# A change to a kernel

A Trainium2 kernel in raw Bass. Each change is traced through the code before it is run; then its result is given, and at the end why.

## The inputs

From the reference program:

~~~python
D_MODEL = 1024
BATCH = 1
SEQ = 512
DEPTH = 1
CHUNK = 64
EPS = 1e-6
NEG = -1e30
SWA_HEADS = 8
SWA_KV_HEADS = 2
SWA_HEAD_DIM = 64
SWA_WINDOW = 128
SWA_WINDOW_CHUNKS = SWA_WINDOW // CHUNK
MLA_HEADS = 8
MLA_Q_RANK = 256
MLA_KV_RANK = 128
MLA_NOPE_DIM = 64
MLA_ROPE_DIM = 32
MLA_V_DIM = 64
MLA_Q_BLOCK = 128
ROPE_THETA = 10000.0
SWA_Q_COLS = SWA_HEADS * SWA_HEAD_DIM
SWA_KV_COLS = SWA_KV_HEADS * SWA_HEAD_DIM
IN_COLS = SWA_Q_COLS + 2 * SWA_KV_COLS + MLA_Q_RANK + MLA_KV_RANK + MLA_ROPE_DIM
D_MIX = SWA_HEADS * SWA_HEAD_DIM + MLA_HEADS * MLA_V_DIM
PEER_HEADS = 8
PEER_N_KEYS = 128
PEER_N_EXPERTS = PEER_N_KEYS * PEER_N_KEYS
PEER_KEY_DIM = 128
PEER_TOPK = 16
PEER_TOKEN_BLOCK = 128
kernel_name = "hybrid_swa_mla_peer_adaln_block"
_drawn_inputs = setup_inputs
def setup_inputs(seed: int = 0) -> dict:
    key = jax.random.key(seed)
    ks = jax.random.split(key, 24)
    f32 = jnp.float32
    L = DEPTH
    def nrm(k, shape, scale):
        return jax.random.normal(k, shape, f32) * scale
    def gain(k, shape):
        return 1.0 + 0.05 * jax.random.normal(k, shape, f32)
    x = jax.random.normal(ks[0], (BATCH, SEQ, D_MODEL), f32)
    c = jax.random.normal(ks[1], (BATCH, D_MODEL), f32)
    positions = (jnp.arange(SEQ, dtype=jnp.int32)[None, :]
                 + jax.random.randint(ks[2], (BATCH, 1), 0, 1024, dtype=jnp.int32))
    return {
        'x': x,
        'c': c,
        'positions': positions,
        'w_ada': nrm(ks[3], (L, D_MODEL, 6 * D_MODEL), 0.5 * D_MODEL ** -0.5),
        'b_ada': nrm(ks[4], (L, 6 * D_MODEL), 0.02),
        'norm1_g': gain(ks[5], (L, D_MODEL)),
        'norm2_g': gain(ks[6], (L, D_MODEL)),
        'w_in': nrm(ks[7], (L, D_MODEL, IN_COLS), D_MODEL ** -0.5),
        'swa_q_norm': gain(ks[8], (L, SWA_HEAD_DIM)),
        'swa_k_norm': gain(ks[9], (L, SWA_HEAD_DIM)),
        'swa_sinks': nrm(ks[10], (L, SWA_HEADS), 1.0),
        'mla_q_a_norm': gain(ks[11], (L, MLA_Q_RANK)),
        'mla_kv_a_norm': gain(ks[12], (L, MLA_KV_RANK)),
        'mla_w_uq': nrm(ks[13], (L, MLA_Q_RANK, MLA_HEADS * (MLA_NOPE_DIM + MLA_ROPE_DIM)), MLA_Q_RANK ** -0.5),
        'mla_w_ukv': nrm(ks[14], (L, MLA_KV_RANK, MLA_HEADS * (MLA_NOPE_DIM + MLA_V_DIM)), MLA_KV_RANK ** -0.5),
        'mla_q_norm': gain(ks[15], (L, MLA_NOPE_DIM + MLA_ROPE_DIM)),
        'mla_k_norm': gain(ks[16], (L, MLA_NOPE_DIM + MLA_ROPE_DIM)),
        'w_out': nrm(ks[17], (L, D_MIX, D_MODEL), D_MIX ** -0.5),
        'peer_w_query': nrm(ks[18], (L, D_MODEL, PEER_HEADS * PEER_KEY_DIM), D_MODEL ** -0.5),
        'peer_sub_keys': nrm(ks[19], (L, PEER_HEADS, 2, PEER_N_KEYS, PEER_KEY_DIM // 2), (PEER_KEY_DIM // 2) ** -0.5),
        'peer_u': nrm(ks[20], (L, PEER_N_EXPERTS, D_MODEL), D_MODEL ** -0.5),
        'peer_v': nrm(ks[21], (L, PEER_N_EXPERTS, D_MODEL), PEER_HEADS ** -0.5),
    }
def setup_inputs(seed=0):
    import zlib
    import numpy as np
    out = dict(_drawn_inputs(seed))
    spreads = {}
    factors = {'norm1_g': 4.591,
     'swa_q_norm': 6.842,
     'swa_k_norm': 7.026,
     'mla_q_a_norm': 8.0,
     'mla_kv_a_norm': 4.289,
     'mla_q_norm': 8.0,
     'mla_k_norm': 8.0,
     'norm2_g': 5.47}
    for name, (base, spread) in spreads.items():
        noise = np.random.default_rng([zlib.crc32(name.encode()), seed]).standard_normal(out[name].shape)
        drawn = base * np.exp(spread * noise) if base else spread * noise
        out[name] = __import__('jax').numpy.asarray(drawn.astype(out[name].dtype))
    for name, factor in factors.items():
        out[name] = (out[name] * factor).astype(out[name].dtype)
    return out
~~~

## The kernel

This version passes the check below. Parts that the changes do not touch are left out, as marked.

~~~python
import concourse.bass as bass
from concourse import mybir
from concourse.alu_op_type import AluOpType as ALU
from contextlib import ExitStack
F32 = mybir.dt.float32
F32R = mybir.dt.float32r
I32 = mybir.dt.int32
U32 = mybir.dt.uint32
ACT = mybir.ActivationFunctionType
X = mybir.AxisListType.X
P = 128
D = 1024
T = 512
KD = D // P
TT = T // P
# ... lines 16 to 29 left out
PH, NK, KTOP, PD = 8, 128, 16, 64
NT = NK
# ... lines 32 to 45 stand in the diff
PW = 260
PI2_A, PI2_B, PI2_C = 6.28125, 0.0019350051879882812, 3.019916050e-07
# ... lines 48 to 50 left out
def build(nc, xT, c, positions, position_cols, w_ada, b_ada, norm1_g, norm2_g, w_in, swa_q_norm, swa_k_norm,
# ... lines 52 to 54 left out
    with ctx:
        def sem(name):
            return ctx.enter_context(nc.semaphore(name))
        BASE = 16512
        END = 229344
        def region(start, entries):
            out, at = [], start
            for name, shape, dt in entries:
                size = 4
                for s in shape[1:]:
                    size *= s
                out.append(nc.alloc_sbuf_tensor_at(name, shape, dt, offset=at))
                at += (size + 31) // 32 * 32
            assert at <= END, (name, at - END)
            return out, at
        (res, ident, ones, iota, cT, b_cols, ada, g1, g2, gs, eps, spent, rms2), at0 = region(BASE, [
            ("res", [P, KD, T], F32),
            ("ident", [P, P], F32), ("ones", [P, P], F32), ("iota", [P, P], F32),
            ("cT", [P, KD], F32), ("b_cols", [P, 6 * KD], F32), ("ada", [P, 6 * KD], F32),
            ("g1", [P, KD], F32), ("g2", [P, KD], F32), ("gs", [P, KD], F32), ("eps", [P, 1], F32), ("spent", [P, 3], F32), ("rms2", [P, TT], F32)])
        ring, at1 = region(at0, [(f"ring{i}", [P, KD, CH], F32) for i in range(3)])
        (hT,), at2 = region(at1, [("hT", [P, KD, T], F32)])
        (oT,), _ = region(at1, [("oT", [P, KD, T], F32)])
        (m_late,), _ = region(at0, [("m_late", [P, 2, 2 * MH, QK], F32)])
        (wlo0, whi0, wlo2), _ = region(at0, [("wlo0", [P, KD, CH], F32R), ("whi0", [P, KD, CH], F32R), ("wlo2", [P, KD, CH], F32R)])
        (oTlo,), _ = region(at1, [("oTlo", [P, KD, T], F32R)])
# ... lines 81 to 104 left out
        ang = kvm_flat[:, 1024:1024 + TT * 32].rearrange("p (t s f) -> p t s f", t=TT, s=2)
        turns = kvm_flat[:, 1280:1280 + TT * 32].rearrange("p (t s f) -> p t s f", t=TT, s=2)
# ... lines 107 to 113 stand in the diff
        (y_more,), _ = region(at2, [("y_more", [P, D], F32)])
        (h2T,), at_h = region(at3, [("h2T", [P, KD, T], F32)])
        (skT, rstd2), at_h = region(at_h, [("skT", [P, PH, NK], F32), ("rstd2", [P, T], F32)])
        (whi1,), _ = region(at_h, [("whi1", [P, KD, CH], F32R)])
        (oThi,), _ = region(at2, [("oThi", [P, KD, T], F32R)])
        (sout0, sout1), at_h = region(at_h, [("sout0", [P, 2 * PH, NK], F32), ("sout1", [P, 2 * PH, NK], F32)])
        (sout2,), _ = region(at0, [("sout2", [P, 2 * PH, NK], F32)])
        sout = (None, sout1, sout0, sout2)
        (accs_late,), at_a = region(at_h, [("accs_late", [P, 2, CH], F32)])
        (s, sv, six, ab, best, bi, bia, qr, IJW, eW, eS), at_t = region(at3, [
            ("s", [P, 2 * PH, NK], F32), ("sv", [P, 2, PH, KTOP], F32), ("six", [P, 2, PH, KTOP], U32),
# ... lines 125 to 131 stand in the diff
        assert at_q <= at_t
        (wS, E, Ef, E2, wg, aa, cc, spread), at_t = region(at_t, [
            ("wS", [P, P], F32), ("E", [P, SLOTS], U32), ("Ef", [P, SLOTS], F32), ("E2", [P, SU - SLOTS], U32),
# ... lines 135 to 137 left out
        raw, at4 = region(at4, [(f"raw{b}", [P, D], F32) for b in range(3)])
        hi, at4 = region(at4, [(f"hi{b}", [P, D], F32R) for b in range(3)])
        lo, at4 = region(at4, [(f"lo{b}", [P, D], F32R) for b in range(3)])
        act_out, at4 = region(at4, [(f"act_out{b}", [P, TD], F32) for b in range(2)])
        rows, at4 = region(at4, [(f"rows{b}", [P, D], F32) for b in range(3)])
        row_res, _ = region(BASE, [(f"row_res{b}", [P, D], F32) for b in range(4)])
        x_part = rows[0]
# ... lines 145 to 156 stand in the diff
        sixf = ps[:, 1, 0:2 * SLOTS].rearrange("p (a h k) -> p a h k", a=2, h=PH)
# ... lines 158 to 164 stand in the diff
        keys = nc.dram_tensor("keys", (TT, P, 2 * PH * NK), F32).ap()
# ... lines 166 to 244 left out
        w_ready = sem("w_ready")
        oh_used = sem("oh_used")
        g_sb = sem("g_sb")
        g_out = sem("g_out")
# ... lines 249 to 254 left out
        x_cols = sem("x_cols")
        x_tok_ready = sem("x_tok_ready")
        e_ready = sem("e_ready")
# ... lines 258 to 263 stand in the diff
        row_in = [sem(f"row_in{b}") for b in range(NROWS)]
        row_used = sem("row_used")
        aa_gelu = sem("aa_gelu")
        cc_ready = sem("cc_ready")
# ... lines 268 to 273 stand in the diff
        a_out = [sem(f"a_out{b}") for b in range(2)]
        gate_in = [sem(f"gate_in{b}") for b in range(2)]
        act_back = [sem(f"act_back{b}") for b in range(4)]
        c_mul = sem("c_mul")
        c_hi = sem("c_hi")
        c_lo = sem("c_lo")
# ... lines 280 to 339 left out
            return slice(half * HT, (half + 1) * HT)
# ... lines 341 to 373 stand in the diff
            return of[:, :, ND * P:T]
        def gathered_more(of):
            return of[:, :, TD:ND * P].unsqueeze(3).to_broadcast([P, KD, XT, XR])
        block = ctx.enter_context(nc.Block())
        @block.sync
        def _(sp):
            def load_chunk(n):
# ... lines 381 to 383 left out
                _, w, j, cols = chunks[n]
# ... lines 385 to 397 left out
            sp.wait_ge(mix_ps, NMIX)
# ... lines 399 to 405 stand in the diff
                sp.dma_start(raw[m % 3][:], src).then_inc(t_in[m % 3], 16)
# ... lines 407 to 415 left out
            for p in range(1, TT):
# ... lines 417 to 433 stand in the diff
                    if m == (6 if p == 1 else build_at[p - 1] + 3):
                        sp.wait_ge(s_free, p)
                        sp.wait_ge(s_out[p], 16)
                        sp.dma_start(s[:].rearrange("p a n -> p (a n)"), keys[p]).then_inc(s_in, 16)
# ... lines 438 to 453 stand in the diff
            for n in range(NT):
# ... lines 455 to 459 left out
            sp.wait_ge(row_used, 2 * SU - 5)
            sp.dma_start(res[:, KD // 2:KD, :], x1[:, KD // 2:KD, :]).then_inc(x1_in[0], 16)
            sp.wait_ge(row_used, 2 * SU)
# ... lines 463 to 468 left out
        def _(pool):
# ... lines 470 to 477 left out
            def sum_squares(out, squares, ready, done, count):
                for k in range(1, count):
                    pool.wait_ge(ready, k + 1)
                    if k > 1:
                        pool.wait_ge(done, k - 1)
                    nc.gpsimd.tensor_tensor(out, squares[:, 0, :] if k == 1 else out, squares[:, k, :], ALU.add).then_inc(done, 1)
# ... lines 484 to 493 left out
            def low_u(m):
                pool.wait_ge(t_hi, m + 1)
                nc.gpsimd.tensor_tensor(lo[m % 3][:], raw[m % 3][:], hi[m % 3][:].bitcast(F32), ALU.subtract).then_inc(u_lo, 1)
            def gather(g):
# ... lines 498 to 505 left out
                table, slot_ = (u_rows, g) if g < SU else (v_rows, g - SU)
                at = E[:, slot_:slot_ + 1] if slot_ < SLOTS else E2[:, slot_ - SLOTS:slot_ - SLOTS + 1]
                nc.gpsimd.indirect_dma_start(rows[g % NROWS], None, table,
# ... lines 509 to 515 stand in the diff
                    g += 1
            while g < 2 * SU:
# ... lines 518 to 520 left out
        def _(act):
            steps = [0]
            def settled(ins):
                steps[0] += 1
                ins.then_inc(act_step, 1)
                act.wait_ge(act_step, steps[0])
            act.sem_inc(gelu_done, 1)
            act.sem_inc(g_sb, 2)
# ... lines 529 to 549 left out
            nc.scalar.activation(rstd1, ps[:, 6, :], ACT.Sqrt, bias=eps[:], scale=1.0 / D).then_inc(sd1, 1)
            for j in direct:
                act.wait_ge(ada_row, direct.index(j) + 1)
                nc.scalar.activation(ada_rows(j)[:, 0:row_cols(j)], row_ps(j)[:, 0:row_cols(j)], ACT.Copy).then_inc(ada_row_sb, 1)
# ... lines 554 to 561 left out
            def copy_z(n, tt):
# ... lines 563 to 569 left out
                nc.scalar.activation(dst, src, ACT.Copy).then_inc(z_sb, 1)
# ... lines 571 to 591 left out
            for tt in range(TT):
                act.wait_ge(zt_ps, tt + 1)
                nc.scalar.activation(kcT[:, :, tt * P:(tt + 1) * P], ps[:, tt, :].rearrange("p (g t) -> p g t", g=4),
                                     ACT.Copy).then_inc(zt_sb, 1)
            def copy_projections(tt):
# ... lines 597 to 599 left out
                nc.scalar.activation(mq[:, 512:768], ps[:, 1, 0:256], ACT.Copy).then_inc(up_sb, 1)
                act.wait_ge(up_ps, 2 * tt + 2)
                nc.scalar.activation(kvm[:, tt, :], ps[:, 2:4, :].rearrange("p a b -> p (a b)"), ACT.Copy).then_inc(up_sb, 1)
# ... lines 603 to 615 left out
            def copy_queries(tt):
                act.wait_ge(zq_ps, tt + 1)
                nc.scalar.activation(qTs[:, :, tt * P:(tt + 1) * P], ps[:, tt, :].rearrange("p (g t) -> p g t", g=SG),
                                     ACT.Copy).then_inc(zq_sb, 1)
# ... lines 620 to 660 left out
            def exponentials(u):
                kind, b, _, _ = units[u]
# ... lines 663 to 674 left out
            def copy_pt(u):
                kind, b, _, _ = units[u]
# ... lines 677 to 680 left out
                nc.scalar.activation(pt[:, u % 3, slots_, :], ps[:, 4 + u % 2, :].rearrange("p (s q) -> p s q", q=P)[:, slots_, :],
                                     ACT.Copy).then_inc(pt_sb, 1)
# ... lines 683 to 689 left out
            for u in range(NU):
# ... lines 691 to 702 left out
                if 24 <= u < 24 + KD // 2:
                    nc.scalar.activation(oThi[:, u - 24, :], oT[:, u - 24, :], ACT.Copy).then_inc(o_hi, 1)
            def high_w(key):
                n = place[key]
                act.wait_ge(chunk_in[slot[n][0]], 16 * (slot[n][1] + 1))
                nc.scalar.activation(parts[key][0][:], chunk(n), ACT.Copy).then_inc(w_hi, 1)
            act.wait_ge(o_sb, NU)
            for k in range(KD // 2, KD):
                nc.scalar.activation(oThi[:, k, :], oT[:, k, :], ACT.Copy).then_inc(o_hi, 1)
# ... lines 712 to 723 left out
            def root_half(half):
                act.wait_ge(ms2, half + 1)
                cols = slice(2 * half, 2 * half + 2)
                nc.scalar.activation(rms2[:, cols], ps[:, 5, cols], ACT.Sqrt, bias=eps[:], scale=1.0 / D).then_inc(sd2, 1)
# ... lines 728 to 743 left out
            def high(m):
# ... lines 745 to 749 left out
                nc.scalar.activation(hi[m % 3][:], raw[m % 3][:], ACT.Copy).then_inc(t_hi, 1)
            for h in range(PH):
                act.wait_ge(qp_ps, h + 1)
                nc.scalar.activation(qpT[:, h, :], ps[:, h % 4, :], ACT.Copy).then_inc(qp_sb, 1)
# ... lines 754 to 769 left out
            def gelu(n):
                act.wait_ge(a_ps, n + 1)
                act.wait_ge(a_out[n % 2], 16 * (n // 2 + 1))
# ... lines 773 to 791 stand in the diff
                nc.scalar.activation(eW[:], eW[:], ACT.Exp).then_inc(best_exp, 1)
            def high_c(n):
# ... lines 794 to 820 stand in the diff
                    if n == search_at[p] + (9 if p == 0 else 14):
                        weights(p)
            high_c(2)
# ... lines 824 to 829 stand in the diff
        def _(pe):
# ... lines 831 to 833 left out
            def modulation(j):
                order = prepared.index(j)
                pe.wait_ge(acc_done, order + 1)
                for q in range(CH // P):
                    col = j * (CH // P) + q
# ... lines 839 to 859 left out
            pe.sem_inc(oh_used, 2)
# ... lines 861 to 971 left out
            def transposes(u):
                kind, b, _, _ = units[u]
# ... lines 974 to 982 left out
            def values(u):
                kind, b, sub, j0 = units[u]
                pe.wait_ge(pt_sb, u + 1)
                if u >= 2:
                    pe.wait_ge(o_sb, u - 1)
                tiles = key_tiles(kind, b)
                for slot, j, _, kb in pt_slots(kind, b):
                    half = j
                    v = z[:, kb, Z_V + half * SD:Z_V + (half + 1) * SD]
                    last = nc.tensor.matmul(ps[64 * half:64 * half + 64, out_bank(u), 0:P], v, pt[:, u % 3, slot, :],
                                            start=(kb == tiles[0]), stop=(kb == tiles[-1]))
                last.then_inc(o_ps, 1)
# ... lines 995 to 1029 left out
            def product4(key, hi_of, lo_of, hi_ready, lo_ready, w_count, done):
# ... lines 1031 to 1039 left out
                for j in range(4):
                    for k in range(KD):
                        last = nc.tensor.matmul(ps[:, j, :], wlo[:, k, j * P:(j + 1) * P], hi_of(k), start=False, stop=(k == KD - 1))
                    last.then_inc(done, 1)
# ... lines 1044 to 1115 left out
            for h in range(4, PH):
# ... lines 1117 to 1119 left out
                product(ps[:, h % 4, :], ("query", 1), (h % 4) * P, lambda k: h2hi[:, k, :], lambda k: h2lo[:, k, :]).then_inc(qp_ps, 1)
                if h in (4, 6):
                    modulation({4: 10, 6: 11}[h])
            pe.wait_ge(qp_ps, PH)
# ... lines 1124 to 1143 left out
            def turn_tokens(part, done):
                pe.wait_ge(x_cols, done)
                if done == 1:
                    pe.wait_ge(s_copied, TT)
                else:
                    pe.wait_ge(row_used, SLOTS)
                for k in range(KD):
                    cols = slice(k * P, (k + 1) * P)
# ... lines 1152 to 1158 stand in the diff
                    cols = slice(k * P, (k + 1) * P)
                    nc.tensor.matmul(out, hi[n % 3][:, cols], dense(h2hi, k), start=(k == 0), stop=False)
# ... lines 1161 to 1168 stand in the diff
                for t in range(HB):
                    last = nc.tensor.matmul(ps[:, 2 + half, t * P:(t + 1) * P], ohJ[half][:, t, :], ohW[half][:, t, :],
                                            start=True, stop=True)
                last.then_inc(oh_used, 1)
            def turn_slots(p):
                pe.wait_ge(ijw_ready, p)
                for f in range(3):
                    last = nc.tensor.transpose(ps[:, 6, f * P:(f + 1) * P], IJW[:, f, :, :], ident[:])
# ... lines 1177 to 1193 stand in the diff
                pe.wait_ge(v_lo, n + 1)
                pe.wait_ge(c_lo, n + 1)
                if n == 0:
                    pe.wait_ge(g_sb, NGROUPS + 2)
                for d in (1, 2, 3, 6, 7, 4, 5, 0) if n == 0 else range(KD):
                    if n == 0 and d == 7:
                        pe.wait_ge(gelu_done, NT + 1)
                    if n == 0 and d == 4:
                        pe.wait_ge(row_used, SU)
# ... lines 1203 to 1213 left out
            pe.wait_ge(c_lo, NT)
            for d in D_LAST:
# ... lines 1216 to 1222 left out
                if d == D_LAST[0]:
                    pe.wait_ge(row_used, 2 * SU)
                    pe.wait_ge(spread_ready, 1)
                nc.tensor.transpose(ps[:, d, ND * P:T], y_tok[:, cols], ident[:])
                nc.tensor.matmul(ps[:, d, TD:ND * P], y_more[:, cols], spread[:], start=True, stop=True).then_inc(y_ps, 1)
        @block.vector
        def _(dve):
            steps = [0]
            def settled(ins):
                steps[0] += 1
                ins.then_inc(dve_step, 1)
                dve.wait_ge(dve_step, steps[0])
            tt_ = nc.vector.tensor_tensor
# ... lines 1236 to 1328 left out
            nc.vector.tensor_scalar(rz[:, :, SH:10], ss[:, :, SH:10], 1.0 / SD, EPS, ALU.mult, ALU.add).then_inc(z_var, 1)
# ... lines 1330 to 1340 left out
            def sum_queries(tt):
                dve.wait_ge(zq_stat, tt + 1)
                nc.vector.tensor_reduce(ss[:, tt, 0:SH], zsq_q.rearrange("p (h d) -> p h d", d=SD), X, ALU.add).then_inc(zq_summed, 1)
# ... lines 1344 to 1395 left out
            def bias_and_max(u):
# ... lines 1397 to 1409 left out
                else:
                    settled(nc.vector.memset(ps[0:64, u % 3, b * P + 64:(b + 1) * P], NEG))
                    nc.vector.tensor_reduce(nm[:, u % 4, 0:1], ps[:, u % 3, 0:nk], X, ALU.max, negate=True).then_inc(biased, 1)
            def scale_probs(u):
                kind, b, _, _ = units[u]
# ... lines 1415 to 1443 left out
            def low_w(key, count):
                dve.wait_ge(w_hi, count)
                whi, wlo = parts[key]
                tt_(wlo[:], chunk(place[key]), whi[:].bitcast(F32), ALU.subtract).then_inc(w_split, 1)
# ... lines 1448 to 1451 left out
            for k in range(KD):
                dve.wait_ge(o_hi, k + 1)
                tt_(oTlo[:, k, :], oT[:, k, :], oThi[:, k, :].bitcast(F32), ALU.subtract).then_inc(o_split, 1)
# ... lines 1455 to 1457 left out
            for m in range(KD - 2):
                dve.wait_ge(mix_ps, m + 1)
                nc.vector.scalar_tensor_tensor(out=res[:, m, :], in0=ps[:, m % 4, :], scalar=ada[:, 2 * KD + m:2 * KD + m + 1],
                                               in1=res[:, m, :], op0=ALU.mult, op1=ALU.add).then_inc(x1_ready, 1)
                if m == 4:
                    modulate(7)
            def add_mix(i):
                m, half, bank = LAST_MIX[i]
                dve.wait_ge(mix_ps, KD - 2 + i + 1)
                nc.vector.scalar_tensor_tensor(out=res[:, m, half_of(half)], in0=ps[:, bank, half_of(half)],
                                               scalar=ada[:, 2 * KD + m:2 * KD + m + 1],
                                               in1=res[:, m, half_of(half)], op0=ALU.mult, op1=ALU.add).then_inc(x1_ready, 1)
            def low_w_half(key, count, half):
                dve.wait_ge(w_hi, count)
# ... lines 1472 to 1484 left out
            def low_h2(half, k):
                dve.wait_ge(h2_hi, half * KD + k + 1)
                nc.vector.scalar_tensor_tensor(out=h2lo[:, k, half_of(half)], in0=h2T[:, k, half_of(half)],
                                               scalar=ada[:, 3 * KD + k:3 * KD + k + 1],
                                               in1=h2hi[:, k, half_of(half)].bitcast(F32), op0=ALU.add, op1=ALU.subtract).then_inc(h2_split, 1)
# ... lines 1490 to 1534 left out
            def row_dot(g):
                if g == SLOTS:
                    dve.wait_ge(x_tok_ready, 2)
                dve.wait_ge(row_in[g % NROWS], 16 * (g // NROWS + 1))
                row = rows[g % NROWS]
                nc.vector.scalar_tensor_tensor(out=row, in0=row, scalar=1.0, in1=x_tok, op0=ALU.mult, op1=ALU.mult,
                                               accum_out=aa[:, g:g + 1]).then_inc(row_used, 1)
            def search(p, pause):
# ... lines 1543 to 1553 left out
                if p == 0:
                    dve.wait_ge(key_ps, TT)
# ... lines 1556 to 1563 stand in the diff
                settled(nc.vector.tensor_copy(first_ps, sv[:, 0, :, :]))
                tt_(cand[:, :, 0:half * KTOP].rearrange("p h (i j) -> p h i j", j=KTOP),
                    first_ps[:, :, 0:half].unsqueeze(3).to_broadcast([P, PH, half, KTOP]),
# ... lines 1567 to 1569 left out
                tt_(eW[:], best[:], best[:, :, 0:1].to_broadcast([P, PH, KTOP]), ALU.subtract).then_inc(best_ready, 1)
# ... lines 1571 to 1575 left out
                settled(nc.vector.scalar_tensor_tensor(out=past_ps, in0=qr[:, 0, :, :], scalar=float(half),
                                                       in1=qr_ps, op0=ALU.is_ge, op1=ALU.mult))
                tt_(ab[:, 0, :, :], qr[:, 0, :, :], past_ps, ALU.add)
# ... lines 1579 to 1591 stand in the diff
                settled(nc.vector.reciprocal(eR, eS[:]))
# ... lines 1593 to 1600 stand in the diff
                    .then_inc(eq_ready, 1)
                tt_(ohJ[half][:], each, ps[:, 6, P + col:P + col + HB].unsqueeze(2).to_broadcast([P, HB, P]), ALU.is_equal)\
                    .then_inc(oh_ready, 1)
            tt_(x_part[:].rearrange("p (k c) -> p k c", k=KD), gathered(h2hi).bitcast(F32), gathered(h2lo).bitcast(F32), ALU.add)\
                .then_inc(x_cols, 1)
            settled(search(0, lambda: None))
            def expert_numbers():
                return nc.vector.scalar_tensor_tensor(out=Ef[:].rearrange("p (h k) -> p h k", h=PH), in0=IJW[:, 0, :, :], scalar=float(NK),
                                                      in1=IJW[:, 1, :, :], op0=ALU.mult, op1=ALU.add)
            settled(expert_numbers())
            nc.vector.tensor_copy(E[:], Ef[:]).then_inc(e_ready, 1)
# ... lines 1612 to 1620 stand in the diff
                pauses = 0
                def pause():
                    nonlocal pauses
                    fill((pauses + 1) * FILL[p] // PAUSES - pauses * FILL[p] // PAUSES)
# ... lines 1625 to 1656 stand in the diff
                tt_(lo[m % 3][:], raw[m % 3][:], hi[m % 3][:].bitcast(F32), ALU.subtract).then_inc(v_lo, 1)
            def row_sum(n):
# ... lines 1659 to 1666 left out
                else:
# ... lines 1668 to 1678 stand in the diff
            weigh(0)
# ... lines 1680 to 1696 left out
            for i, d in enumerate(D_LAST):
# ... lines 1698 to 1700 left out
                nc.vector.scalar_tensor_tensor(out=res[:, d, :], in0=ps[:, d, :], scalar=ada[:, 5 * KD + d:5 * KD + d + 1],
                                               in1=res[:, d, :], op0=ALU.mult, op1=ALU.add).then_inc(y_sb, 1)
def kernel(**inputs):
# ... lines 1704 to 1709 left out
    sent = {
# ... lines 1711 to 1728 left out
    sent = {n: np.ascontiguousarray(v) for n, v in sent.items()}
# ... lines 1730 to 1736 left out
~~~

## The check

Each version is built for the chip and then run in the instruction-level simulator with its race detector on. The run must end, and the outputs must be finite and agree with the reference within bounds. A version can fail by a data race, a semaphore race, a deadlock, NaN or inf, wrong values, a read of memory that it has not written, or a refusal by the build. The simulator fills memory that was never written with NaN and refuses most reads of bytes that still belong to an earlier tile.

## Change 1, to the kernel above

~~~diff
--- before.py
+++ after.py
@@ -32,14 +32,14 @@
 HB = 4
 CH = 512
 DOT_BANKS = (7, 0)
-TORD = (3, 0, 1, 2)
+TORD = (3, 2, 0, 1)
 ND = TT - 1
 XT = 32
 XR = P // XT
 TD = ND * P - XT
 SLOTS = PH * KTOP
 SU = SLOTS + SLOTS // XR
-S0, SEARCH, BUILD, GP, GB = 9, 15, P // (2 * HB), 16, 4
+S0, SEARCH, GP, GB = 11, 17, 16, 4
 NROWS = 7
 NC = KTOP // 2 * (KTOP + 1)
 MASKED = 1e33
@@ -107,7 +107,9 @@
         spare = [qkT[:].rearrange("p a t -> p (a t)")[:, 4096:8192].rearrange("p (k n) -> p k n", k=KD),
                  qkc[:].rearrange("p a g t -> p (a g t)").rearrange("p (k n) -> p k n", k=KD)]
         rstd1 = pb[:].rearrange("p a j k -> p (a j k)")[:, 0:T]
+        (stage_few,), _ = region(at0, [("stage_few", [P, NT, P - XT], F32)])
         (stage,), at_c = region(at0, [("stage", [P, NT, P], F32)])
+        stages = {p: stage_few if TORD[p] == ND - 1 else stage for p in range(1, TT)}
         assert at_c == at2
         (qpT,), _ = region(at1, [("qpT", [P, PH, T], F32)])
         (h2hi, h2lo), at3 = region(at2, [("h2hi", [P, KD, T], F32R), ("h2lo", [P, KD, T], F32R)])
@@ -125,7 +127,7 @@
             ("ab", [P, 2, PH, KTOP], F32), ("best", [P, PH, KTOP], F32), ("bi", [P, PH, KTOP], U32),
             ("bia", [P, 2, PH, KTOP], U32), ("qr", [P, 2, PH, KTOP], F32), ("IJW", [P, 3, PH, KTOP], F32),
             ("eW", [P, PH, KTOP], F32), ("eS", [P, PH], F32)])
-        (eq,), at_q = region(at_t, [("eq", [P, KTOP, 2, PH, KTOP], F32)])
+        (eq,), at_q = region(at_t, [("eq", [P, 2, PH, KTOP, KTOP], F32)])
         (cand, eqI), at_t = region(at_t, [("cand", [P, PH, NC], F32), ("eqI", [P, 2, HB, P], F32)])
         ohJ, at_t = region(at_t, [(f"ohJ{b}", [P, HB, P], F32) for b in range(2)])
         ohW, at_t = region(at_t, [(f"ohW{b}", [P, HB, P], F32) for b in range(2)])
@@ -145,12 +147,13 @@
         rows = [t[:] for t in rows + row_res]
         (late,), at_l = region(END - KD * CH * 4, [("late", [P, KD, CH], F32)])
         spare.append(late[:])
-        gate, at5 = region(at3, [(f"gate{b}", [P, ND - 1, GB, P], F32) for b in range(2)])
-        act_in, at5 = region(at5, [(f"act_in{b}", [P, TD], F32) for b in range(4)])
-        cf, at5 = region(at5, [(f"cf{b}", [P, TD], F32) for b in range(2)])
+        gate, at5 = region(at3, [(f"gate{b}", [P, ND, GB, P], F32) for b in range(2)])
+        act_in, at5 = region(at5, [(f"act_in{b}", [P, ND * P], F32) for b in range(4)])
+        cf, at5 = region(at5, [(f"cf{b}", [P, ND * P], F32) for b in range(2)])
         chi, at5 = region(at5, [(f"chi{b}", [P, TD], F32R) for b in range(4)])
         clo, at5 = region(at5, [(f"clo{b}", [P, TD], F32R) for b in range(4)])
-        (y_tok,), at5 = region(at5, [("y_tok", [P, D], F32)])
+        (y_tok,), at_y = region(at_t, [("y_tok", [P, D], F32)])
+        assert at_y <= at_a
         assert at5 <= at_t - 2 * SLOTS * 4 - 4 * (3 * SU + 2 * XT)
         ps = ctx.enter_context(nc.psum_tensor("ps", [P, 8, 512], F32))
         ada_ps = ps[:, 7, 0:6 * KD]
@@ -158,7 +161,7 @@
         first_ps = ps[:, 2, 0:SLOTS].rearrange("p (h k) -> p h k", h=PH)
         qr_ps, past_ps = (ps[:, 2, a * SLOTS:(a + 1) * SLOTS].rearrange("p (h k) -> p h k", h=PH) for a in (1, 2))
         eR = ps[:, 2, 3 * SLOTS:3 * SLOTS + PH]
-        gates = nc.dram_tensor("gates", (ND - 1, P, NT, P), F32).ap()
+        gates = {p: nc.dram_tensor(f"gates{p}", (P, NT, stages[p].shape[2]), F32).ap() for p in range(1, TT - 1)}
         gelus = nc.dram_tensor("gelus", (NT, P, TD), F32).ap()
         x1 = nc.dram_tensor("x1", (P, KD, T), F32).ap()
         more = nc.dram_tensor("more", (2, XT, SLOTS), F32).ap()
@@ -258,6 +261,7 @@
         x1_out = sem("x1_out")
         x1_in = [sem(f"x1_in{b}") for b in range(2)]
         more_ready = sem("more_ready")
+        resident = sem("resident")
         more_out = sem("more_out")
         more_in = sem("more_in")
         spread_ready = sem("spread_ready")
@@ -268,6 +272,7 @@
         t_in = [sem(f"t_in{b}") for b in range(3)]
         t_hi = sem("t_hi")
         u_lo = sem("u_lo")
+        own_lo = sem("own_lo")
         v_lo = sem("v_lo")
         a_ps = sem("a_ps")
         gelu_done = sem("gelu_done")
@@ -341,33 +346,55 @@
         z_order = (1, 2, 0)
         def z_bank(q):
             return q % 6 if q < 2 * TT else 6
-        build_at = {p: S0 + (p - 1) * (SEARCH + BUILD) + SEARCH for p in range(1, TT)}
-        search_at = {p: build_at[p] - SEARCH for p in range(1, TT)}
-        search_at[0] = 0
-        steps_of = {p: BUILD if p < TT - 1 else BUILD - XT // (2 * HB) for p in range(1, TT)}
-        tail_at = build_at[TT - 1] + steps_of[TT - 1]
-        building = {build_at[p] + i: (p, i) for p in range(1, TT) for i in range(steps_of[p])}
-        FILL, PAUSES, LAST = {1: 9, 2: 10, 3: 10}, 15, NT - 4
-        MORE_TILES = NT - 4 - (tail_at + 2)
-        def products(i):
-            return 3 if i % 4 == 3 else 2
+        groups_of = {p: (P - XT if TORD[p] == ND - 1 else P) // HB for p in range(1, TT)}
+        GROUPS_A_TILE = {p: 2 if p < TT - 1 else 1 for p in range(1, TT)}
+        first_group = {p: sum(groups_of[e] for e in range(1, p)) for p in range(1, TT + 1)}
+        search_at, build_at = {0: 0}, {}
+        for p in range(1, TT):
+            search_at[p] = S0 if p == 1 else build_at[p - 1] + groups_of[p - 1] // GROUPS_A_TILE[p - 1]
+            build_at[p] = search_at[p] + SEARCH
+        building = {}
+        for p in range(1, TT):
+            for quad in range(groups_of[p]):
+                building.setdefault(build_at[p] + quad // GROUPS_A_TILE[p], (p, []))[1].append(quad)
+        tail_at = build_at[TT - 1] + groups_of[TT - 1] // GROUPS_A_TILE[TT - 1]
+        assert tail_at < NT - 4
+        FILL, PAUSES, LAST = {1: 10, 2: 12, 3: 12}, 15, NT - 4
+        turn_at = build_at[TT - 1] + 15
+        rows_at, done = {}, FILL[1]
+        for n in sorted(building):
+            p = building[n][0]
+            if n == build_at[p] and p > 1:
+                done += FILL[p]
+            if p < TT - 1:
+                rows_at[n] = 3 if (n - build_at[p]) % 4 == 3 else 2
+            elif n == turn_at - 1:
+                rows_at[n] = SLOTS - done
+            else:
+                rows_at[n] = 0 if n == turn_at else min(2, SU - done)
+            done += rows_at[n]
+            assert n != turn_at or done == SLOTS
+        assert done == SU
         row_step = []
         for p in range(1, TT):
-            row_step += [search_at[p] + 2 + j * (SEARCH - 2) // FILL[p] for j in range(FILL[p])]
-            row_step += [build_at[p] + i for i in range(steps_of[p]) for _ in range(products(i))]
-        assert len(row_step) >= SLOTS
+            row_step += [search_at[p] + 2 + j * PAUSES // FILL[p] for j in range(FILL[p])]
+            row_step += [n for n in sorted(building) if building[n][0] == p for _ in range(rows_at[n])]
         sums_at = [j * LAST // SU for j in range(SU)]
-        more_at = tail_at + 2 + MORE_TILES
-        row_step = row_step[:SLOTS] + [tail_at + 2 + j * MORE_TILES // (SU - SLOTS) for j in range(SU - SLOTS)] + \
-            [NT + n for n in sums_at]
+        more_at = tail_at + 3
+        row_step += [NT + n for n in sums_at]
         assert len(row_step) == 2 * SU
+        own_low = list(range(build_at[TT - 1] + 3, tail_at, 3))
+        def low_done(m):
+            mine = sum(o <= m for o in own_low)
+            return (own_lo, mine) if m in own_low else (u_lo, m + 1 - mine)
         D_LAST = tuple(range(KD // 2, KD)) + tuple(range(KD // 2))
         assert [(2 * SU - j) % NROWS for j in (7, 6)] == [5, 6]
         x_tok = ps[:, 4:6, :].rearrange("p a c -> p (a c)")
         v_rows = v_tiles.rearrange("n p d -> (n p) d")
-        def group(p, i, half):
-            return (p - 1) * 2 * BUILD + 2 * i + half
-        NGROUPS = 2 * sum(steps_of.values())
+        def group(p, c):
+            return first_group[p] + c
+        NGROUPS = first_group[TT]
+        assert all(g % 2 == 0 for g in first_group.values())
         def dense(of, k):
             return of[:, k, 0:TD]
         def gathered(of):
@@ -399,7 +426,7 @@
             sp.dma_start(skT[:], sub_keys).then_inc(sk_in, 16)
             def load_tile(m):
                 if 3 <= m < NT + 3:
-                    sp.wait_ge(u_lo, m - 2)
+                    sp.wait_ge(*low_done(m - 3))
                 elif m >= NT + 3:
                     sp.wait_ge(v_lo, m - NT - 2)
                 src = u_tiles[m] if m < NT else v_tiles[m - NT]
@@ -417,17 +444,18 @@
                 sp.wait_ge(s_copied, p + 1)
                 sp.dma_start(keys[p], sout[p][:].rearrange("p a n -> p (a n)")).then_inc(s_out[p], 16)
             def send_gates(p, part):
-                sp.wait_ge(g_sb, p * 2 * BUILD + 2)
+                sp.wait_ge(g_sb, first_group[p + 1] + 2)
                 part_ = slice(part * (NT // GP), (part + 1) * (NT // GP))
-                sp.dma_start(gates[p - 1, :, part_, :], stage[:, part_, :]).then_inc(g_out, 16)
+                sp.dma_start(gates[p][:, part_, :], stages[p][:, part_, :]).then_inc(g_out, 16)
             def load_weights(n):
                 if n >= 4:
                     sp.wait_ge(c_mul, n - 3)
                 if n % GB == 0:
                     b = n // GB
-                    sp.dma_start(gate[b % 2][:], gates[:, :, n:n + GB, :].rearrange("a p i t -> p a i t")).then_inc(gate_in[b % 2], 16)
+                    for p in range(1, TT - 1):
+                        sp.dma_start(gate[b % 2][:, TORD[p], :, 0:stages[p].shape[2]], gates[p][:, n:n + GB, :]).then_inc(gate_in[b % 2], 16)
                 sp.wait_ge(a_out[n % 2], 16 * (n // 2 + 2))
-                sp.dma_start(act_in[n % 4][:], gelus[n]).then_inc(act_back[n % 4], 16)
+                sp.dma_start(act_in[n % 4][:, 0:TD], gelus[n]).then_inc(act_back[n % 4], 16)
             for m in range(6, NT + 2):
                 load_tile(m)
                 for p in range(1, TT):
@@ -438,16 +466,16 @@
                 for p in range(2, TT):
                     if 0 <= m - 4 - search_at[p] < GP:
                         send_gates(p - 1, m - 4 - search_at[p])
-                if m == build_at[TT - 1] + 6:
+                if m == build_at[1] + 6:
                     sp.wait_ge(more_ready, 1)
                     sp.dma_start(more[0], Ef[P - XT:P, :]).then_inc(more_out, 16)
                     sp.dma_start(more[1], IJW[P - XT:P, 2, :, :].rearrange("p h k -> p (h k)")).then_inc(more_out, 16)
-                if m == build_at[TT - 1] + 8:
+                if m == build_at[1] + 8:
                     sp.wait_ge(more_out, 32)
                     sp.dma_start(E2[:].bitcast(F32), more[0].rearrange("t (r k) -> (t r) k", r=XR)).then_inc(more_in, 16)
                     sp.dma_start(wg[:, SLOTS:SU], more[1].rearrange("t (r k) -> (t r) k", r=XR)).then_inc(more_in, 16)
-                if m == tail_at + 4:
-                    sp.wait_ge(oh_used, NGROUPS + 2)
+                if m == tail_at:
+                    sp.wait_ge(w_ready, TT - 1)
                     sp.wait_ge(g_out, 16 * GP * (ND - 1))
                     for n in range(4):
                         load_weights(n)
@@ -509,7 +537,8 @@
                                              bass.IndirectOffsetOnAxis(ap=at, axis=0)).then_inc(row_in[g % NROWS], 16)
             g = 0
             for m in range(NT):
-                low_u(m)
+                if m not in own_low:
+                    low_u(m)
                 most = g + (1 if m < build_at[1] else 3)
                 while g < min(2 * SU, most) and (row_step[g - NROWS] <= m - 2 if g >= NROWS else m >= S0 + 3 + g):
                     gather(g)
@@ -773,19 +802,21 @@
                 nc.scalar.activation(act_out[n % 2][:], ps[:, DOT_BANKS[n % 2], 0:TD], ACT.Gelu).then_inc(gelu_done, 1)
                 act.wait_ge(gelu_done, n + 3)
                 act.dma_start(gelus[n], act_out[n % 2][:]).then_inc(a_out[n % 2], 16)
-            def weigh_one_hot(p, i, half):
-                q = group(p, i, half)
-                if q == group(p, 0, 0):
+            def weigh_one_hot(p, c):
+                q = group(p, c)
+                half = q % 2
+                if c == 0:
                     act.wait_ge(w_ready, p)
                 act.wait_ge(eq_ready, q + 1)
                 for t in range(HB):
-                    col = (2 * i + half) * HB + t
+                    col = c * HB + t
                     last = nc.scalar.activation(ohW[half][:, t, :], eqI[:, half, t, :], ACT.Copy, scale=wS[:, col:col + 1])
                 last.then_inc(ohw_ready, 1)
-            def copy_gates(p, i, half):
-                q, col = group(p, i, half), (2 * i + half) * HB
+            def copy_gates(p, c):
+                q, col = group(p, c), c * HB
+                half = q % 2
                 act.wait_ge(oh_used, q + 3)
-                nc.scalar.activation(stage[:, :, col:col + HB],
+                nc.scalar.activation(stages[p][:, :, col:col + HB],
                                      ps[:, 2 + half, :].rearrange("p (t i) -> p i t", t=HB), ACT.Copy).then_inc(g_sb, 1)
             def weights(p):
                 act.wait_ge(best_ready, p + 1)
@@ -794,27 +825,34 @@
                 act.wait_ge(c_mul, n + 1)
                 if n >= 4:
                     act.wait_ge(y_ps, n - 3)
-                nc.scalar.activation(chi[n % 4][:], cf[n % 2][:], ACT.Copy).then_inc(c_hi, 1)
+                nc.scalar.activation(chi[n % 4][:], cf[n % 2][:, 0:TD], ACT.Copy).then_inc(c_hi, 1)
+            def copy_resident(b):
+                if b >= 2:
+                    act.wait_ge(c_mul, GB * (b - 1))
+                nc.scalar.activation(gate[b % 2][:, TORD[TT - 1], :, :], stage[:, b * GB:(b + 1) * GB, :], ACT.Copy).then_inc(resident, 1)
             for n in range(NT):
                 if n >= 1:
                     high(n + 2)
                 if n in building:
-                    p, i = building[n]
-                    for half in range(2):
-                        weigh_one_hot(p, i, half)
+                    p, cs = building[n]
+                    for c in cs:
+                        weigh_one_hot(p, c)
                     gelu(n)
-                    if i == 0 and p == 1:
+                    if n == build_at[p] and p == 1:
                         act.wait_ge(s_out[1], 16)
                         act.wait_ge(s_out[3], 16)
-                    if i == 0 and p >= 2:
+                    if n == build_at[p] and p >= 2:
                         act.wait_ge(g_out, 16 * GP * (p - 1))
-                    for half in range(2):
-                        copy_gates(p, i, half)
+                    for c in cs:
+                        copy_gates(p, c)
                     continue
                 if n == more_at:
                     act.wait_ge(row_used, SU)
                     nc.scalar.activation(ps[:, 1, 0:SU], aa[:], ACT.Gelu).then_inc(aa_gelu, 1)
                 gelu(n)
+                if n == tail_at:
+                    copy_resident(0)
+                    copy_resident(1)
                 if n >= NT - 2:
                     high_c(n - (NT - 2))
                 for p in range(TT):
@@ -824,6 +862,8 @@
             for n in range(NT):
                 if n + 2 < NT:
                     high(NT + n + 2)
+                if n >= 4 and n % GB == 3 and n + 5 < NT:
+                    copy_resident((n + 5) // GB)
                 if n + 3 < NT:
                     high_c(n + 3)
         @block.tensor
@@ -1152,7 +1192,7 @@
                     last = nc.tensor.transpose(x_tok[:, cols], part[:, cols], ident[:])
                 last.then_inc(x_tok_ready, 1)
             def dot(n):
-                pe.wait_ge(u_lo, n + 1)
+                pe.wait_ge(*low_done(n))
                 pe.wait_ge(gelu_done, n + 1)
                 out = ps[:, DOT_BANKS[n % 2], 0:TD]
                 for k in range(KD):
@@ -1161,8 +1201,9 @@
                     nc.tensor.matmul(out, hi[n % 3][:, cols], dense(h2lo, k), start=False, stop=False)
                     last = nc.tensor.matmul(out, lo[n % 3][:, cols], dense(h2hi, k), start=False, stop=(k == KD - 1))
                 last.then_inc(a_ps, 1)
-            def token_gates(p, i, half):
-                q = group(p, i, half)
+            def token_gates(p, c):
+                q = group(p, c)
+                half = q % 2
                 pe.wait_ge(oh_ready, q + 1)
                 pe.wait_ge(ohw_ready, q + 1)
                 pe.wait_ge(g_sb, q + 1)
@@ -1177,17 +1218,17 @@
                 last.then_inc(ijw_ps, 1)
             for n in range(NT):
                 if n in building:
-                    p, i = building[n]
-                    if i == 0:
+                    p, cs = building[n]
+                    if n == build_at[p]:
                         turn_slots(p)
+                    if n == turn_at:
+                        turn_tokens(y_tok, 2)
                     dot(n)
-                    for half in range(2):
-                        token_gates(p, i, half)
+                    for c in cs:
+                        token_gates(p, c)
                 else:
                     if n == 4:
                         turn_tokens(x_part, 1)
-                    if n == tail_at + 1:
-                        turn_tokens(y_tok, 2)
                     dot(n)
             def mix(n):
                 m = NT + n
@@ -1556,8 +1597,8 @@
                     for sent in range(1, TT):
                         dve.wait_ge(s_out[sent], 16)
                 if p >= 2:
-                    dve.wait_ge(oh_used, group(p - 1, steps_of[p - 1], 0) + 2)
-                    dve.wait_ge(g_sb, group(p - 1, steps_of[p - 1], 0) + 2)
+                    dve.wait_ge(oh_used, first_group[p] + 2)
+                    dve.wait_ge(g_sb, first_group[p] + 2)
                 nc.vector.tensor_copy(sixf, six[:])
                 half = KTOP // 2
                 second = sv[:, 1, :, :]
@@ -1579,13 +1620,15 @@
                 settled(tt_(ab[:, 1, :, :], qr[:, 1, :, :], past_ps, ALU.subtract))
                 for j in range(KTOP):
                     last = nc.vector.scalar_tensor_tensor(
-                        out=eq[:, j, :, :, :], in0=ab[:], scalar=float(j),
+                        out=eq[:, :, :, :, j], in0=ab[:], scalar=float(j),
                         in1=sixf[:, :, :, j].unsqueeze(3).to_broadcast([P, 2, PH, KTOP]),
                         op0=ALU.is_equal, op1=ALU.mult)
                     if j % 6 == 5:
                         pause()
                 settled(last)
-                settled(nc.vector.tensor_reduce(IJW[:, 0:2, :, :], eq[:].rearrange("p j a h k -> p a h k j"), X, ALU.add))
+                if p == 2:
+                    dve.wait_ge(more_out, 32)
+                settled(nc.vector.tensor_reduce(IJW[:, 0:2, :, :], eq[:], X, ALU.add))
                 pause()
                 dve.wait_ge(best_exp, p + 1)
                 settled(nc.vector.tensor_reduce(eS[:], eW[:], X, ALU.add))
@@ -1593,8 +1636,9 @@
                 pause()
                 out = wg[:, 0:SLOTS].rearrange("p (h k) -> p h k", h=PH) if p == 0 else IJW[:, 2, :, :]
                 return tt_(out, eW[:], eR.unsqueeze(2).to_broadcast([P, PH, KTOP]), ALU.mult)
-            def one_hot(p, i, half):
-                q, col = group(p, i, half), (2 * i + half) * HB
+            def one_hot(p, c):
+                q, col = group(p, c), c * HB
+                half = q % 2
                 dve.wait_ge(oh_used, q + 1)
                 each = iota[:].unsqueeze(1).to_broadcast([P, HB, P])
                 tt_(eqI[:, half, :, :], each, ps[:, 6, col:col + HB].unsqueeze(2).to_broadcast([P, HB, P]), ALU.is_equal)\
@@ -1612,9 +1656,12 @@
             settled(nc.vector.memset(aa[:], 0.0))
             nc.vector.tensor_reduce(spread[:], ident[:].rearrange("p (t r) -> p t r", r=XR), X, ALU.add).then_inc(spread_ready, 1)
             g = 0
+            def low_u(m):
+                dve.wait_ge(t_hi, m + 1)
+                tt_(lo[m % 3][:], raw[m % 3][:], hi[m % 3][:].bitcast(F32), ALU.subtract).then_inc(own_lo, 1)
             def fill(count):
                 nonlocal g
-                for _ in range(min(count, SLOTS - g)):
+                for _ in range(count):
                     row_dot(g)
                     g += 1
             for p in range(1, TT):
@@ -1625,32 +1672,38 @@
                     pauses += 1
                 search(p, pause).then_inc(ijw_ready, 1)
                 assert pauses == PAUSES
-                if p == TT - 1:
-                    settled(expert_numbers())
-                    nc.vector.tensor_copy(Ef[:].bitcast(U32), Ef[:]).then_inc(more_ready, 1)
                 dve.wait_ge(ijw_ps, p)
                 nc.vector.tensor_copy(wS[:], ps[:, 6, 2 * P:3 * P]).then_inc(w_ready, 1)
-                for i in range(steps_of[p]):
-                    for half in range(2):
-                        one_hot(p, i, half)
-                    fill(products(i))
-            assert g == SLOTS
+                for n in sorted(building):
+                    if building[n][0] != p:
+                        continue
+                    for c in building[n][1]:
+                        one_hot(p, c)
+                    if n == build_at[1]:
+                        settled(expert_numbers())
+                        nc.vector.tensor_copy(Ef[:].bitcast(U32), Ef[:]).then_inc(more_ready, 1)
+                    if n + 1 in own_low:
+                        low_u(n + 1)
+                    if n == turn_at - 3:
+                        tt_(y_tok[:].rearrange("p (k t r) -> p k t r", k=KD, r=XR), gathered_more(h2hi).bitcast(F32),
+                            gathered_more(h2lo).bitcast(F32), ALU.add).then_inc(x_cols, 1)
+                    fill(rows_at[n])
+            assert g == SU
             def weigh(n):
                 b, r = n // GB, n % GB
-                dve.wait_ge(gate_in[b % 2], 16 * (b // 2 + 1))
+                dve.wait_ge(gate_in[b % 2], 16 * (TT - 2) * (b // 2 + 1))
                 dve.wait_ge(act_back[n % 4], 16 * (n // 4 + 1))
                 if n == 0:
                     dve.wait_ge(g_sb, NGROUPS + 2)
+                if r == 0:
+                    dve.wait_ge(resident, b + 1)
                 if n >= 2:
                     dve.wait_ge(c_lo, n - 1)
-                c, a = cf[n % 2], act_in[n % 4]
-                sent = (ND - 1) * P
-                tt_(c[:, 0:sent].rearrange("p (a t) -> p a t", t=P), a[:, 0:sent].rearrange("p (a t) -> p a t", t=P),
-                    gate[b % 2][:, :, r, :], ALU.mult)
-                tt_(c[:, sent:TD], a[:, sent:TD], stage[:, n, 0:TD - sent], ALU.mult).then_inc(c_mul, 1)
+                tt_(cf[n % 2][:].rearrange("p (a t) -> p a t", t=P), act_in[n % 4][:].rearrange("p (a t) -> p a t", t=P),
+                    gate[b % 2][:, :, r, :], ALU.mult).then_inc(c_mul, 1)
             def low_c(n):
                 dve.wait_ge(c_hi, n + 1)
-                tt_(clo[n % 4][:], cf[n % 2][:], chi[n % 4][:].bitcast(F32), ALU.subtract).then_inc(c_lo, 1)
+                tt_(clo[n % 4][:], cf[n % 2][:, 0:TD], chi[n % 4][:].bitcast(F32), ALU.subtract).then_inc(c_lo, 1)
             def low_v(n):
                 m = NT + n
                 dve.wait_ge(t_hi, m + 1)
@@ -1668,11 +1721,10 @@
                     dve.wait_ge(row_used, g)
                     nc.vector.scalar_tensor_tensor(out=y[:], in0=row, scalar=cc[:, n:n + 1], in1=y[:],
                                                    op0=ALU.mult, op1=ALU.add).then_inc(row_used, 1)
-            dve.wait_ge(oh_used, NGROUPS + 2)
-            tt_(y_tok[:].rearrange("p (k t r) -> p k t r", k=KD, r=XR), gathered_more(h2hi).bitcast(F32), gathered_more(h2lo).bitcast(F32), ALU.add)\
-                .then_inc(x_cols, 1)
-            for g in range(SLOTS, SU):
-                row_dot(g)
+            for b in range(4):
+                nc.vector.memset(act_in[b][:, TD:ND * P], 0.0)
+            for b in range(2):
+                nc.vector.memset(gate[b][:, ND - 1, :, P - XT:P], 0.0)
             dve.wait_ge(aa_gelu, 1)
             dve.wait_ge(more_in, 32)
             tt_(cc[:], ps[:, 1, 0:SU], wg[:], ALU.mult).then_inc(cc_ready, 1)
~~~

### Trace

1. Hunks in order.
- Constants: TORD becomes (3, 2, 0, 1), S0 = 11, SEARCH = 17, BUILD goes.
- `stage_few` [P, 128, 96] and `stages` are added at at0.
- eq is laid out with j innermost.
- gate gains a third plane, act_in and cf widen to 384, and y_tok moves to at_t.
- `gates` becomes two DRAM tensors, and semaphores `resident` and `own_lo` are new.
- The schedule tables are rebuilt, with `own_low` and `low_done`.
- SP: tile loads, gate sends and loads, and the `more` transfers move.
- Pool: skips own_low tiles.
- ACT: group-based one-hots and `copy_resident`.
- PE: dot wait, group-based token_gates, turn_tokens at turn_at.
- DVE: search waits, own low_u, y_tok earlier, row dots to SU, one-product weigh, memsets.

2. The schedule by hand. groups_of = {1: 24, 2: 32, 3: 32}, and first_group = 0, 24, 56, 88. search_at is 11, 40, 73 and build_at is 28, 57, 90. tail_at = 90 + 32 = 122, below 124. Building covers 28..39, 57..72 and 90..121.
Rows: 10 + 27 = 37, +12 + 36 = 85, +12 = 97, then 14 trips of 2 give 125. n = 104 gives 3 (128), n = 105 gives 0, and 106..121 give 32, total 160 = SU. Both `done` asserts hold, and row_step has 320 entries.

3. Space, offsets from at3. IJW ends at 15872, the small search buffers at 16416, cand/eqI/ohJ/ohW at 33056, and spread at 36768 by the printed shapes and names. eq is 16384 bytes and ends at 32800, inside. at5 is 12288 + 6144 + 3072 + 5632 + 5632 = 32768, against a limit of 36768 − 1024 − 2176 = 33568. y_tok ends at 40864 and at_a is 43008. All fit.

4. Does y_tok overwrite live data? It covers sout1 (30720..38912) and accs_late. sout1 leaves by `s_out[1]`, which SP and DVE wait for; the printed modulations run before the token phase, and y_tok is written only at n = 102. Closed as far as printed.

5. The own low halves. `own_low` is 93, 96, ..., 120. DVE writes lo for n + 1 at n = 92, 95, ..., 119, behind `dve.wait_ge(t_hi, m + 1)`; ACT issues high(m) two tiles ahead, so t_hi arrives from iteration m − 2. low_done(93) = (own_lo, 1) and low_done(94) = (u_lo, 94), matching 94 Pool calls for 0..92 and 94. Counts agree.

6. turn_tokens(y_tok, 2) at n = 105 waits for row_used 128 and x_cols 2. DVE gives x_cols at 102 and the 128th row at 104, neither needing PE's tile 105. `row_dot(128)` at n = 106 waits for x_tok_ready 2, which PE gives at 105. No cycle.

7. The extra tokens. TORD[1] = 2 = ND − 1, so p = 1 holds them; expert_numbers at n = 28 reads that IJW. Search 2 waits for `more_out` 32 before overwriting IJW. SP issues at m = 34, after more_ready. Ordered.

8. Sends. send_gates(1) runs at m = 44..59 behind g_sb 26, and ACT at n = 57 waits for g_out 256. SP's load_tile(59) needs low half 56, for which ACT's high ran at n = 54. The second round, m = 77..92 against n = 90, has the same slack.

9. SP now writes gate and act_in at m = 122 after `w_ready` 3. These span 0..18432, below eqI at 20768. They hold only search buffers, whose readers precede the wS copy (IJW by PE precedes ijw_ps 3). The DVE memsets touch columns 352..383 and plane 2, columns 96..127, disjoint from the DMAs (0:TD and 0:96). Each pair of gate loads gives 32, as weigh counts. Legal.

10. copy_resident(0) reads stage, just written by ACT's copy_gates at n = 121. Is the read ordered within ACT? gelu(122) lies between, and its `act.wait_ge(gelu_done, n + 3)` waits on a later ACT instruction's completion. The Trainium skill states that the ScalarE queue is strict FIFO, so the earlier stage write precedes it. Closed.

11. Which blocks does copy_resident cover? At n = tail_at it runs for b = 0 and 1. In the mix loop the guard is `if n >= 4 and n % GB == 3 and n + 5 < NT`, with argument `(n + 5) // GB`. n = 3 fails `n >= 4`. The first trip is n = 7, giving 12 // 4 = 3; then n = 11 gives 4; the last, n = 119, gives 31; n = 123 fails as 128 < 128 is false. Block 2 is never copied. The calls number 2 + 29 = 31, yet 32 blocks exist.

12. Who consumes it? weigh has `if r == 0: dve.wait_ge(resident, b + 1)`. weigh(0) needs 1 and weigh(4) needs 2, both met at tile 122. weigh(8), b = 2, needs resident 3. The third increment comes from copy_resident(3) at ACT's mix trip n = 7.

13. Can ACT reach n = 7? Each trip ends with `high_c(n + 3)`, which begins `act.wait_ge(c_mul, n + 1)` for its own argument. Trip n = 4 runs high_c(7), c_mul 8, met by weigh(7). Trip n = 5 runs high_c(8), needing c_mul 9, which is weigh(8)'s increment. weigh(8) waits for resident 3 on DVE; ACT waits for c_mul 9 before trip 7. Neither moves. No other printed line increments resident, and the name is new, so no left-out line could.

14. Even were ACT to pass, weigh(124) would need 32 and only 31 arrive. SP and PE then starve, and the output is never finished.

15. Weighing: schedule, space, DMA counts and lifetimes all close on the printed lines. The cycle between weigh(8) and high_c(8) is certain on every schedule, so the forecast is that the run stops in a deadlock early in the mix phase, before stale gate values for block 2 could show.

Verdict before the run: it deadlocks (chance of passing: 3 in 100).

### Result

The version failed with a data race.

~~~text
RaceCondition: Single-core race (core 0)
READ(act_in0_161) without proper synchronization with prior op WRITE(act_in0_161) which is DVE instruction #1552, but this READ is only synchronized with DVE instructions through #1551.
Prior Instruction I-17262 : DVE Memset out=[dt.float32@act_in0_161_set+352:[[384, 128], [1, 32]]] mode=Const constant=0 
Current Instruction I-17275 : DVE TensorTensor wait:S[resident]>=1 out=[dt.float32@cf0_165_set:[[384, 128], [1, 384]]] in=[dt.float32@act_in0_161_set:[[384, 128], [1, 384]], dt.float32@gate0_159_set:[[1536, 128], [512, 3], [1, 128]]] op=AluOpType.mult  update:S[c_mul]++1
~~~

## Trying a fix

The READ is DVE #I-17275, the product of `weigh(0)`, over all 384 columns of `act_in0`. The WRITE is I-17262, DVE instruction #1552, the new memset of columns 352 to 383. None of the six memsets increments a semaphore; the waits before `weigh(0)` count other increments, which order DVE only through #1551. Issue order on one engine is no completion. The widened one-product `weigh` set it off; the `gate` memsets have the same slip. A DVE completion after the last memset must be awaited before `weigh(0)`; `settled` on the `gate` memsets, which come last, covers all six, as `settled(last)` covers the `eq` loop. Steps 11 to 13 named a second fault hidden behind it: `n >= 4` skips `copy_resident(2)`, so `weigh(8)` never gets `resident` 3. The guard must admit trip 3.

~~~diff
--- before.py
+++ after.py
@@ -863,5 +863,5 @@
                 if n + 2 < NT:
                     high(NT + n + 2)
-                if n >= 4 and n % GB == 3 and n + 5 < NT:
+                if n % GB == 3 and n + 5 < NT:
                     copy_resident((n + 5) // GB)
                 if n + 3 < NT:
@@ -1725,5 +1725,5 @@
                 nc.vector.memset(act_in[b][:, TD:ND * P], 0.0)
             for b in range(2):
-                nc.vector.memset(gate[b][:, ND - 1, :, P - XT:P], 0.0)
+                settled(nc.vector.memset(gate[b][:, ND - 1, :, P - XT:P], 0.0))
             dve.wait_ge(aa_gelu, 1)
             dve.wait_ge(more_in, 32)
~~~

Both `settled` waits precede `weigh(0)`, so every memset has finished before its columns are read. Dropping `n >= 4` makes trip 3 copy block 2, giving 2 + 30 = 32 copies for 32 blocks. Its wait for `c_mul` 4 is already met, because trip 2 ran `high_c(5)`, which waited for 6; `weigh(0)` to `weigh(3)` have then read `gate[0]`. No space changes. The remaining risk is a fault in the mix phase, which the run had barely entered. Chance of passing: 85 in 100.

The patched version passed the check.

The run confirms that both edits together pass the check; the version was not run on a chip. The patch cures the reported race. It waits twice where one wait on the last `gate` memset would do, since that covers all six, and gives up no part of the change. The try went too far in saying that both `gate` memsets have the slip. By the printed lines `gate[1]` is first read by `weigh(4)`, which waits for `c_lo` 3, and `low_c` gives those increments on DVE after the memsets. A wait on the `gate[0]` memset alone would therefore also do (not run). The guard edit was tested only in the same run, so the deadlock of block 2 rests on the printed lines.

## Why change 1 failed

The rule of the check is that a read on the engine that wrote the bytes needs an explicit drain between the two, or a wait for the write's completion or, on DVE as in the patch, for that of a later compute instruction. It agrees with the Trainium skill's page "VectorE: DVE Perf Modes", by which the drain after a DVE instruction does not make a same-engine read-after-write safe and AWS's compiler treats one as needing a semaphore. On a chip the reported pair should be harmless (not run). That page measured one intervening DVE op as enough, and five memsets and the `cc` product intervene. Also, the padded columns reach only the tail of cf, and `high_c` and `low_c` read `0:TD`.

The passing kernel had no memset there: `act_in` and `gate` came by DMA behind semaphores, and the third token tile was read straight from `stage`.

The second fault has its own rule: a wait for a count needs a producer for each unit of it, issued on a path that does not itself wait for the consumer.

The trace in hindsight. Step 9 went wrong. It said the memsets touch "columns 352..383 and plane 2, columns 96..127, disjoint from the DMAs" and ended "Legal." It checked the memsets against the DMA writes and never against their reader, `weigh`, on the same engine. Step 15's claim that lifetimes close repeated the error.

Steps 11 to 14 found a second fault that the code supports. The run stopped at `weigh(0)`, earlier, so the deadlock was not run. In the patched version the guard admits n = 3, and the check passes. The forecast of failure was right, but the kind was not: the race comes earlier than the deadlock.

To carry over. When a change adds a write that a later instruction on the same engine reads, such as a memset of padding on DVE, look before that read for an explicit drain, or for a wait which counts the completion of the write or of a later compute instruction on DVE. Disjointness from the DMAs that fill the rest does not order the pair.
